# A change to a kernel

A Trainium2 kernel in Tile for eight cores. Each change is traced through the code before it is run; then its result is given, and at the end why.

## The inputs

From the reference program:

~~~python
D_MODEL = 1024
BATCH = 1
SEQ = 1024
DEPTH = 1
DEC_BATCH = 1
DEC_SEQ = 512
PAST_LEN = 128
MIX_WIDTH = D_MODEL
MLA_HEADS = 8
QK_NOPE = 64
QK_ROPE = 32
V_HEAD = 64
MLA_WIDTH = MLA_HEADS * V_HEAD
Q_LORA = 256
KV_LORA = 256
FNET_GROUPS = 4
FNET_WIDTH = MIX_WIDTH - MLA_WIDTH
FNET_GROUP_DIM = FNET_WIDTH // FNET_GROUPS
IN_COLS = Q_LORA + KV_LORA + QK_ROPE + FNET_WIDTH
D_FF = 2816
CONV_W = 3
ROPE_THETA = 10000.0
RMS_EPS = 1e-6
Q_BLOCK = 128
ATTN_SCALE = 1.0 / math.sqrt(QK_NOPE + QK_ROPE)
kernel_name = "hybrid_mla_fnet_convffn_encoder"
_drawn_inputs = setup_float32
def setup_float32(seed: int = 0) -> dict:
    key = jax.random.key(0)
    ks = jax.random.split(key, 20)
    f32 = jnp.float32
    def nrm(k, shape, fan_in):
        return jax.random.normal(k, shape, f32) * (fan_in ** -0.5)
    def gain(k, dim):
        return 1.0 + 0.02 * jax.random.normal(k, (DEPTH, dim), f32)
    return {
        "x_prompt": jax.random.normal(ks[0], (BATCH, SEQ, D_MODEL), f32),
        "x_sample": jax.random.normal(ks[1], (DEC_BATCH, DEC_SEQ, D_MODEL), f32),
        "g_pre_mix": gain(ks[2], D_MODEL),
        "w_in": nrm(ks[3], (DEPTH, D_MODEL, IN_COLS), D_MODEL),
        "g_q": gain(ks[4], Q_LORA),
        "w_uq": nrm(ks[5], (DEPTH, Q_LORA, MLA_HEADS * (QK_NOPE + QK_ROPE)), Q_LORA),
        "g_kv": gain(ks[6], KV_LORA),
        "w_ukv": nrm(ks[7], (DEPTH, KV_LORA, MLA_HEADS * (QK_NOPE + V_HEAD)), KV_LORA),
        "w_fnet": nrm(ks[8], (DEPTH, FNET_GROUPS, FNET_GROUP_DIM, FNET_GROUP_DIM), FNET_GROUP_DIM),
        "w_out": nrm(ks[9], (DEPTH, MIX_WIDTH, D_MODEL), MIX_WIDTH),
        "g_post_mix": gain(ks[10], D_MODEL),
        "g_pre_ffn": gain(ks[11], D_MODEL),
        "w_gate": nrm(ks[12], (DEPTH, D_MODEL, D_FF), D_MODEL),
        "w_up": nrm(ks[13], (DEPTH, D_MODEL, D_FF), D_MODEL),
        "conv_w": nrm(ks[14], (DEPTH, CONV_W, D_FF), CONV_W),
        "conv_b": 0.01 * jax.random.normal(ks[15], (DEPTH, D_FF), f32),
        "w_down": nrm(ks[16], (DEPTH, D_FF, D_MODEL), D_FF),
        "g_post_ffn": gain(ks[17], D_MODEL),
    }
def setup_float32(seed=0):
    import zlib
    import numpy as np
    out = dict(_drawn_inputs(seed))
    spreads = {}
    factors = {'g_pre_mix': 3.33,
     'g_q': 8.0,
     'g_kv': 8.0,
     'g_post_mix': 3.536,
     'g_pre_ffn': 3.388,
     'conv_b': 22.834,
     'g_post_ffn': 17.762}
    for name, (base, spread) in spreads.items():
        noise = np.random.default_rng([zlib.crc32(name.encode()), seed]).standard_normal(out[name].shape)
        drawn = base * np.exp(spread * noise) if base else spread * noise
        out[name] = __import__('jax').numpy.asarray(drawn.astype(out[name].dtype))
    for name, factor in factors.items():
        out[name] = (out[name] * factor).astype(out[name].dtype)
    return out
def setup_inputs():
    return {k: jnp.asarray(v).astype(jnp.bfloat16) for k, v in setup_float32(0).items()}
~~~

## The kernel

This version passes the check below.

~~~python
import math
import ml_dtypes
import numpy as np
import concourse.bass as bass
from concourse import mybir
from concourse.libnrt import PhysicalAddress, get_dma_mask_from_physical, logical_to_physical_core_id
BF = mybir.dt.bfloat16
FH = mybir.dt.float16
F32 = mybir.dt.float32
ALU = mybir.AluOpType
AF = mybir.ActivationFunctionType
AX = mybir.AxisListType
ALL = ("core_a", "core_b", "hbm")
GROUPS = [list(range(8))]
EPS = 1e-6
NF = 22
MSCALE = 256.0
def input_shard_spec():
    return {
        "x_prompt": (None, ALL, None),
        "x_sample": (None, ALL, None),
        "w_uq": (None, None, ALL),
        "w_ukv": (None, None, ALL),
    }
def _tables():
    l = np.arange(128)
    a = 2 * np.pi * (np.outer(l, l) % 128) / 128
    sc = 1 / math.sqrt(128)
    ident = np.eye(128)
    cst = np.concatenate([ident, np.cos(a) * sc, -np.sin(a) * sc], 1).astype(np.float16)
    tp = np.zeros((8, 128, 8, 256), np.float16)
    ts = np.zeros((8, 128, 8, 128), np.float16)
    for r in range(8):
        k = np.arange(r * 128, r * 128 + 128)
        s = np.arange(1024).reshape(8, 128)
        a = 2 * np.pi * ((s[:, :, None] * k) % 1024) / 1024
        tp[r, :, :, :128] = (np.cos(a) / 32).transpose(1, 0, 2)
        tp[r, :, :, 128:] = (np.sin(a) / 32).transpose(1, 0, 2)
        k = np.arange(r * 64, r * 64 + 64)
        s = np.arange(512).reshape(8, 64)
        a = 2 * np.pi * ((s[:, :, None] * k) % 512) / 512
        for h in range(2):
            ts[r, h * 64 : h * 64 + 64, :, :64] = (np.cos(a) / math.sqrt(512)).transpose(1, 0, 2)
            ts[r, h * 64 : h * 64 + 64, :, 64:] = (np.sin(a) / math.sqrt(512)).transpose(1, 0, 2)
    tp = tp.reshape(8 * 128, 2048)
    ts = ts.reshape(8 * 128, 1024)
    pos = np.arange(1024, dtype=np.float32)
    inv = 10000.0 ** (-np.arange(0, 32, 2, dtype=np.float32) / 32)
    ang = (pos[:, None] * inv[None, :]).astype(np.float32).T
    c, s = np.cos(ang), np.sin(ang)
    rope = np.concatenate([c, c, -s, s], 0).astype(np.float16)
    rope_all = rope
    rope = np.concatenate([np.concatenate([rope[:, r * 128 : r * 128 + 128], rope[:, r * 64 : r * 64 + 64]], 1) for r in range(8)], 0)
    j = np.arange(128)
    pair = (j[:, None] % 64 == j[None, :] % 64).astype(np.float32)
    return cst, tp, ts, rope, pair, rope_all
def kernel(tc, ins, outs):
    nc = tc.nc
    cst, tp, ts, rope, pair, rope_all = _tables()
    d_cst = nc.inline_tensor(cst, "t_cst")
    d_tp = nc.inline_tensor(tp, "t_tp")
    d_ts = nc.inline_tensor(ts, "t_ts")
    d_rope = nc.inline_tensor(rope, "t_rope")
    d_rall = nc.inline_tensor(rope_all, "t_rall")
    d_pair = nc.inline_tensor(pair, "t_pair")
    pid = nc.partition_id()
    V, S, G, T, Y = nc.vector, nc.scalar, nc.gpsimd, nc.tensor, nc.sync
    x_p, x_s = ins["x_prompt"][0], ins["x_sample"][0]
    w_in, w_out = ins["w_in"][0], ins["w_out"][0]
    SYNC = mybir.DependencyInfo(mybir.DependencyClass.Sync, mybir.DependencyReason.DATA)
    def after(a, b):
        tc.add_manual_dep(a.ins, b.ins.name, SYNC, reason="gate")
    PEE, ACE, DVE, PLE = mybir.EngineType.PE, mybir.EngineType.Activation, mybir.EngineType.DVE, mybir.EngineType.Pool
    with (
        tc.sbuf_pool(name="keep", bufs=1) as keep,
        tc.psum_pool(name="ps", bufs=1) as pp,
    ):
        def b1(name):
            return pp.tile([128, 512], F32, name=name, tag="b1", bufs=3)
        def b2(name):
            return pp.tile([128, 1024], F32, name=name, tag="b2", bufs=2)
        def bo(name):
            return pp.tile([128, 512], F32, name=name, tag="po", bufs=1)
        xr = keep.tile([128, 3, 512], BF, name="xr")
        gT = keep.tile([128, 108], F32, name="gT")
        gpm2 = keep.tile([128, 512], BF, name="gpm2")
        gpf2 = keep.tile([128, 512], BF, name="gpf2")
        cs = keep.tile([128, 384], FH, name="cs")
        pr = keep.tile([128, 128], F32, name="pr")
        eps = keep.tile([128, 1], F32, name="eps")
        ident = cs[:, 0:128]
        T9 = keep.tile([128, 9, 192], FH, name="T9")
        fT = keep.tile([128, 4, 192], FH, name="fT")
        x1 = keep.tile([128, 3, 512], F32, name="x1")
        h2 = keep.tile([128, 8, 196], FH, name="h2")
        hsend = keep.tile([128, 32], FH, name="hsend")
        hall = keep.tile([128, 10, 32], FH, name="hall")
        act = keep.tile([128, NF, 194], BF, name="act")
        wo = keep.tile([128, 8, 1024], BF, name="wo")
        wup = keep.tile([128, 8, 2816], BF, name="wup")
        scr = keep.tile([128, 1024], BF, name="scr")
        st = keep.tile([128, 32], F32, name="st")
        wz = keep.tile([128, 512], BF, name="wz")
        def rstd(dst, ssq, n, p=128):
            S.activation(dst, ssq, AF.Ln, scale=1.0 / n, bias=eps[0:p, :])
            S.activation(dst, dst, AF.Exp, scale=-0.5)
        def warm(n):
            d = bo("warm")
            for _ in range(n):
                T.matmul(d[:], wz[:, 0:128], wz[:], start=True, stop=True)
        with tc.sbuf_pool(name="early", bufs=1) as ea:
            xp = ea.tile([128, 1024], BF, name="xp")
            xs = ea.tile([64, 1024], BF, name="xs")
            win = ea.tile([128, 8, 1056], BF, name="win")
            gr = ea.tile([108, 128], BF, name="gr")
            wkr = ea.tile([128, 8, 64], BF, name="wkr")
            hT = ea.tile([128, 8, 192], FH, name="hT")
            lat = ea.tile([128, 4, 192], FH, name="lat")
            lqa = ea.tile([128, 8, 384], FH, name="lqa")
            lkv = ea.tile([128, 8, 384], FH, name="lkv")
            krs = ea.tile([128, 192], FH, name="krs")
            kall = ea.tile([128, 8, 192], FH, name="kall")
            qall = ea.tile([128, 8, 128], FH, name="qall")
            rpg = ea.tile([128, 1024], FH, name="rpg")
            ub = ea.tile([128, 768], FH, name="ub")
            uall = ea.tile([128, 8, 768], FH, name="uall")
            tpt = ea.tile([128, 8, 256], FH, name="tpt")
            tst = ea.tile([128, 8, 128], FH, name="tst")
            rpo = ea.tile([128, 192], FH, name="rpo")
            wq = ea.tile([128, 2, 128], BF, name="wq")
            wkv = ea.tile([128, 2, 128], BF, name="wkv")
            wf = ea.tile([128, 4, 128], BF, name="wf")
            M12 = ea.tile([128, 2, 512], FH, name="M12")
            qs = ea.tile([128, 512], FH, name="qs")
            ks = ea.tile([128, 512], FH, name="ks")
            va = ea.tile([128, 12, 65], FH, name="va")
            ones = ea.tile([128, 128], BF, name="ones")
            asrc = ea.tile([64, 8, 192], FH, name="asrc")
            GH = [ea.tile([128, 512], FH, name=f"GH{i}") for i in range(3)]
            sq = scr[:, 0:768].rearrange("p (a t) -> p a t", a=4)
            rsb = ea.tile([128, 2, 192], F32, name="rsb")
            xnp = ea.tile([128, 1024], FH, name="xnp")
            xns = ea.tile([64, 1024], FH, name="xns")
            idb = ea.tile([128, 128], BF, name="idb")
            gatet = ea.tile([128, 8], FH, name="gatet")
            rtk = ea.tile([128, 2, 192], FH, name="rtk")
            mx = ea.tile([128, 12], F32, name="mx")
            mh = ea.tile([128, 12], FH, name="mh")
            rc = ea.tile([128, 12], F32, name="rc")
            w3 = w_in.rearrange("(k p) n -> p k n", p=128)
            Y.dma_start(out=xp[:], in_=x_p)
            Y.dma_start(out=xs[:], in_=x_s)
            off = 0
            offs = {}
            Y.dma_start(out=cs[:], in_=d_cst[:, :])
            for n, cnt in (("g_pre_mix", 8), ("g_q", 2), ("g_kv", 2), ("g_pre_ffn", 8), ("conv_b", 22)):
                (Y if n == "g_pre_mix" else G).dma_start(out=gr[off : off + cnt, :], in_=ins[n][0].rearrange("(r c) -> r c", c=128))
                offs[n] = off
                off += cnt
            G.dma_start(out=gr[off : off + 66, :], in_=ins["conv_w"][0].rearrange("j (r c) -> (j r) c", c=128))
            offs["conv_w"] = off
            Y.dma_start(out=win[:, :, 256:544], in_=w3[:, :, 256:544])
            Y.dma_start(out=win[:, :, 0:256], in_=w3[:, :, 0:256])
            Y.dma_start(out=wkv[:], in_=ins["w_ukv"][0].rearrange("(c p) n -> p c n", p=128))
            Y.dma_start(out=wq[:, :, 0:96], in_=ins["w_uq"][0].rearrange("(c p) n -> p c n", p=128))
            Y.dma_start(out=rpo[64:128, :], in_=d_rope[bass.ds(pid * 64, 64), :])
            Y.dma_start(out=win[:, :, 544:1056], in_=w3[:, :, 544:1056])
            Y.dma_start(out=rpg[64:128, :], in_=d_rall[:, :])
            Y.dma_start(out=wf[:], in_=ins["w_fnet"][0].rearrange("g l d -> l g d"))
            with tc.manual_schedule(engines={PEE, ACE, DVE}):
                S.preload_act_table_set("natural_log_exp_and_others")
                V.memset(wz[:], 0.0)
                V.memset(eps[:], EPS)
                V.memset(ones[:], 1.0 / 256)
                G.memset(kall[96:128, :, :], MSCALE)
                G.memset(ks[96:128, :], MSCALE)
                G.memset(va[:, :, 64:65], 1.0)
                G.memset(act[:, :, 128:130], 0.0)
                G.memset(hall[:], 0.0)
                warm(10)
                S.activation(scr[:], xp[:], AF.Square, accum_out=st[:, 0:1])
                rstd(st[:, 0:1], st[:, 0:1], 1024)
                V.scalar_tensor_tensor(xns[:], xs[:], 1.0, xs[:], ALU.mult, ALU.mult, accum_out=st[0:64, 1:2])
                rstd(st[0:64, 1:2], st[0:64, 1:2], 1024, 64)
                V.tensor_copy(idb[:], ident)
                gps = b1("gps")
                gpsb = gps[:].bitcast(BF)
                V.tensor_scalar(xnp[:], xp[:], st[:, 0:1], None, ALU.mult)
                V.tensor_scalar(xns[:], xs[:], st[0:64, 1:2], None, ALU.mult)
                T.transpose(gpsb[:, 0:8], gr[0:8, :], idb[0:8, 0:8])
                V.tensor_copy(gT[:, 0:8], gpsb[:, 0:8])
                for xn, P, c0 in ((xnp, 128, 0), (xns, 64, 128)):
                    tps = b1("tps")
                    tv = tps[:].bitcast(FH).rearrange("p (k t) -> p k t", k=8)[:, :, 0:P]
                    for k in range(8):
                        T.transpose(tv[:, k, :], xn[:, k * 128 : (k + 1) * 128], cs[0:P, 0:P])
                    if P == 128:
                        V.tensor_tensor(hT[:, :, 0:128], tv, gT[:, 0:8].unsqueeze(2).to_broadcast([128, 8, 128]), ALU.mult)
                    else:
                        for k in range(4):
                            S.activation(hT[:, k, 128:192], tv[:, k, :], AF.Copy, scale=gT[:, k : k + 1])
                        V.tensor_tensor(hT[:, 4:8, 128:192], tv[:, 4:8, :], gT[:, 4:8].unsqueeze(2).to_broadcast([128, 4, 64]), ALU.mult)
                warm(4)
                G.tensor_copy(wkr[:, :, 0:32], win[:, :, 512:544])
                G.tensor_copy(wkr[:, :, 32:48], win[:, :, 528:544])
                G.tensor_copy(wkr[:, :, 48:64], win[:, :, 512:528])
                G.tensor_copy(wq[:, :, 96:112], wq[:, :, 80:96])
                G.tensor_copy(wq[:, :, 112:128], wq[:, :, 64:80])
                lps = {}
                def lat_mm(w, i):
                    if i == 0:
                        lps[w] = b1("pl")
                    for k in range(8):
                        T.matmul(lps[w][:, i * 192 : i * 192 + 192], win[:, k, (2 * w + i) * 128 : (2 * w + i) * 128 + 128],
                                 hT[:, k, :], start=k == 0, stop=k == 7)
                    if i == 1:
                        S.activation(sq[:, 2 * w : 2 * w + 2, :], lps[w][:, 0:384].rearrange("p (i t) -> p i t", i=2), AF.Square)
                def lat_norm(w):
                    ms = bo("ms")
                    for i in range(2):
                        T.matmul(ms[:, 0:192], ones[:], sq[:, 2 * w + i, :], start=i == 0, stop=i == 1)
                    rstd(rsb[:, w, :], ms[:, 0:192], 1)
                    for i in range(2):
                        V.scalar_tensor_tensor(lat[:, 2 * w + i, :], lps[w][:, i * 192 : i * 192 + 192],
                                               gT[:, 8 + 2 * w + i : 9 + 2 * w + i], rsb[:, w, :], ALU.mult, ALU.mult)
                gps1 = b1("gps1")
                gps1b = gps1[:].bitcast(BF)
                T.transpose(gps1b[:, 0:12], gr[0:12, :], idb[0:12, 0:12])
                V.tensor_copy(gT[:, 8:12], gps1b[:, 8:12])
            pTs, atk = {}, {}
            lkvv = lkv[:].rearrange("p r (c t) -> p r c t", c=2)
            lqav = lqa[:].rearrange("p r (c t) -> p r c t", c=2)
            def krope():
                pk = b1("pkr")
                for k in range(8):
                    T.matmul(pk[64:128, 0:192], wkr[:, k, :], hT[:, k, :], start=k == 0, stop=k == 7)
                V.tensor_tensor(rtk[64:128, 0, :], pk[64:128, 0:192], rpo[64:128, :], ALU.mult)
                V.tensor_tensor(krs[64:96, :], rtk[64:96, 0, :], rtk[96:128, 0, :], ALU.add)
            pus_ = {}
            def u_mm(k0, k1):
                if k0 == 0:
                    pus_["p"] = b2("pu")
                for k in range(k0, k1):
                    T.matmul(pus_["p"][:, 0:512], hT[:, k, 0:128], win[:, k, 544:1056], start=k == 0, stop=k == 7)
                if k1 == 8:
                    S.activation(ub[:, 0:512], pus_["p"][:, 0:512], AF.Copy)
            def us_mm():
                pus = b2("pus")
                for k in range(8):
                    for h in range(2):
                        T.matmul(pus[h * 64 : h * 64 + 64, 0:256], hT[:, k, 128:192],
                                 win[:, k, 544 + h * 256 : 800 + h * 256], start=k == 0, stop=k == 7)
                S.activation(ub[:, 512:768], pus[:, 0:256], AF.Copy)
            def gains():
                gps2 = b1("gps2")
                gps2b = gps2[:].bitcast(BF)
                T.transpose(gps2b[:, 0:108], gr[:], idb[0:108, 0:108])
                V.tensor_copy(gT[:, 12:108], gps2b[:, 12:108])
            def k_mm():
                pk = [b1("pkk"), b1("pkk")]
                for c in range(2):
                    for h in range(2):
                        T.matmul(pk[h][h * 64 : h * 64 + 64, :].rearrange("p (r t) -> p r t", r=4), wkv[:, c, 0:64],
                                 lkvv[:, h * 4 : h * 4 + 4, c, 0:128], start=c == 0, stop=c == 1)
                S.activation(kall[0:64, 0:4, 0:128], pk[0][0:64, :].rearrange("p (r t) -> p r t", r=4), AF.Copy)
                V.tensor_copy(kall[0:64, 4:8, 0:128], pk[1][64:128, :].rearrange("p (r t) -> p r t", r=4))
            def ks_mm():
                pk = b1("pks")
                for c in range(2):
                    T.matmul(pk[0:64, :].rearrange("p (r t) -> p r t", r=8), wkv[:, c, 0:64], lkvv[:, :, c, 128:192], start=c == 0, stop=c == 1)
                S.activation(ks[0:64, :], pk[0:64, :], AF.Copy)
            def v_mm():
                pvv = b2("pv")
                for r in range(8):
                    for c in range(2):
                        T.matmul(pvv[:, r * 64 : r * 64 + 64], lkvv[:, r, c, 0:128], wkv[:, c, 64:128], start=c == 0, stop=c == 1)
                S.activation(va[:, 0:8, 0:64], pvv[:, 0:512].rearrange("p (r d) -> p r d", r=8), AF.Copy)
            def vs_mm():
                pvv = b2("pvs")
                for r in range(8):
                    h = r % 2
                    for c in range(2):
                        T.matmul(pvv[h * 64 : h * 64 + 64, r // 2 * 64 : r // 2 * 64 + 64], lkvv[:, r, c, 128:192], wkv[:, c, 64:128],
                                 start=c == 0, stop=c == 1)
                S.activation(va[:, 8:12, 0:64], pvv[:, 0:256].rearrange("p (r d) -> p r d", r=4), AF.Copy)
            def q_mm(i):
                pn, pq = b1("pqn"), (bo if i == 1 else b1)("pqr")
                t = 8 if i == 2 else 4
                dst = qs if i == 2 else qall[:, 4 * i : 4 * i + 4, :].rearrange("p r t -> p (r t)")
                pos = slice(512 * (i % 2), 512 * (i % 2) + 512)
                for c in range(2):
                    rhs = lqav[:, :, c, 128:192] if i == 2 else lqav[:, 4 * i : 4 * i + 4, c, 0:128]
                    T.matmul(pq[64:128, :].rearrange("p (r t) -> p r t", r=t), wq[:, c, 64:128], rhs, start=c == 0, stop=c == 1)
                    T.matmul(pn[0:64, :].rearrange("p (r t) -> p r t", r=t), wq[:, c, 0:64], rhs, start=c == 0, stop=c == 1)
                rtq = ea.tile([128, 512], FH, name="rtq", bufs=2)
                V.tensor_tensor(rtq[64:128, :], pq[64:128, :], rpg[64:128, pos], ALU.mult)
                S.activation(dst[0:64, :], pn[0:64, :], AF.Copy)
                V.tensor_tensor(dst[64:96, :], rtq[64:96, :], rtq[96:128, :], ALU.add)
            def pass1(j):
                s1 = b2("s1")
                for h in range(2):
                    T.matmul(s1[:, h * 512 : h * 512 + 512].rearrange("p (r t) -> p r t", r=4), qall[0:96, j, :],
                             kall[0:96, h * 4 : h * 4 + 4, 0:128], start=True, stop=True)
                V.reduce_max(mx[:, j : j + 1], s1[:], AX.X)
            def pass1s(i):
                s1 = b2("s1s")
                for h in range(2):
                    T.matmul(s1[:, h * 512 : h * 512 + 512], qs[0:96, (2 * i + h) * 128 : (2 * i + h) * 128 + 128], ks[0:96, :], start=True, stop=True)
                V.reduce_max(mx[:, 8 + 2 * i : 10 + 2 * i], s1[:].rearrange("p (h k) -> p h k", h=2), AX.X)
            def m12():
                for i in range(2):
                    pm = b1("pm12")
                    T.matmul(pm[:], cs[:, 128 + i * 128 : 256 + i * 128], wf[:].rearrange("l g d -> l (g d)"), start=True, stop=True)
                    S.activation(M12[:, i, :], pm[:], AF.Copy)
            qn = lambda ch: 2 if ch < 4 else 4
            def mhs(ch):
                j = ch * 2
                V.tensor_scalar(mh[:, j : j + qn(ch)], mx[:, j : j + qn(ch)], -1.0 / MSCALE, None, ALU.mult)
            def maxrow(ch):
                pr96 = bo("pr96")
                for qt in range(qn(ch)):
                    T.matmul(pr96[96:97, qt * 128 : qt * 128 + 128], mh[:, ch * 2 + qt : ch * 2 + qt + 1], ident, start=True, stop=True, tile_position=(0, 96))
                if ch < 4:
                    S.activation(qall[96:97, 2 * ch : 2 * ch + 2, :], pr96[96:97, 0:256].rearrange("p (r t) -> p r t", r=2), AF.Copy)
                else:
                    S.activation(qs[96:97, :], pr96[96:97, :], AF.Copy)
            s2s = {}
            def pass2s_mm(i):
                s2s[i] = b2("s2s")
                for j in range(2):
                    kt = 2 * i + j
                    T.matmul(s2s[i][:, j * 512 : j * 512 + 512], ks[0:97, kt * 128 : kt * 128 + 128], qs[0:97, :], start=True, stop=True)
            def pass2s_exp(i):
                if i == 0:
                    pTs[4] = ea.tile([128, 4, 512], FH, name="pT", tag="pT", bufs=3)
                S.activation(pTs[4][:, 2 * i : 2 * i + 2, :].rearrange("p k q -> p (k q)"), s2s[i][:], AF.Exp, scale=1.0 / math.sqrt(96.0))
            def pass2(ch, i):
                if i == 0:
                    pTs[ch] = ea.tile([128, 8, 256], FH, name="pT", tag="pT", bufs=3)
                s2 = b1("s2")
                for j in range(2):
                    T.matmul(s2[:, j * 256 : j * 256 + 256].rearrange("p (r t) -> p r t", r=2), kall[0:97, 2 * i + j, 0:128],
                             qall[0:97, 2 * ch : 2 * ch + 2, :], start=True, stop=True)
                S.activation(pTs[ch][:, 2 * i : 2 * i + 2, :].rearrange("p k q -> p (k q)"), s2[:], AF.Exp, scale=1.0 / math.sqrt(96.0))
            def pv(ch):
                kn = 8 if ch < 4 else 4
                n = qn(ch)
                po = bo("po")
                for qt in range(n):
                    for kt in range(kn):
                        T.matmul(po[:, qt * 65 : qt * 65 + 65], pTs[ch][:, kt, qt * 128 : qt * 128 + 128],
                                 va[:, (8 if ch == 4 else 0) + kt, :], start=kt == 0, stop=kt == kn - 1)
                pov = po[:, 0 : n * 65].rearrange("p (q d) -> p q d", d=65)
                rcv = rc[:, ch * 2 : ch * 2 + n].unsqueeze(2)
                V.reciprocal(rcv, pov[:, :, 64:65])
                atk[ch] = ea.tile([128, n, 64], FH, name="atk", tag=f"atk{n}", bufs=6 - n)
                V.tensor_tensor(atk[ch][:], pov[:, :, 0:64], rcv.to_broadcast([128, n, 64]), ALU.mult)
            def tr(c0, c1):
                pt = bo("pt")
                tiles = [(ch, qt) for ch in range(c0, c1) for qt in range(qn(ch))]
                ptv = pt[0:64, 0 : len(tiles) * 64].bitcast(FH)
                for i, (ch, qt) in enumerate(tiles):
                    T.transpose(ptv[:, i * 128 : i * 128 + 128], atk[ch][:, qt, :], ident)
                if c0 < 4:
                    V.tensor_copy(asrc[:, 2 * c0 : 2 * c1, 0:128], ptv.rearrange("p (r t) -> p r t", t=128))
                else:
                    V.tensor_copy(asrc[:, :, 128:192], ptv.rearrange("p (r t) -> p r t", r=8))
            pgs = {}
            def fa(part, g0, g1):
                if g0 == 0:
                    pgs[part] = b1("pg")
                for g in range(g0, g1):
                    for r in range(8):
                        T.matmul(pgs[part][:, g * 128 : g * 128 + 128].rearrange("p (a t) -> p a t", a=2), uall[:, r, g * 128 : g * 128 + 128],
                                 tpt[:, r, :].rearrange("p (a t) -> p a t", a=2)[:, :, part * 64 : part * 64 + 64], start=r == 0, stop=r == 7)
            def fa_out(part):
                S.activation(GH[part][:], pgs[part][:, 0:512], AF.Copy)
            def fas(g):
                if g == 0:
                    pgs["s"] = b2("pgs")
                pg = pgs["s"]
                for r in range(8):
                    for h in range(2):
                        T.matmul(pg[:, h * 512 + g * 128 : h * 512 + g * 128 + 128], uall[h * 64 : h * 64 + 64, r, 512 + g * 128 : 640 + g * 128],
                                 tst[h * 64 : h * 64 + 64, r, :], start=r == 0, stop=r == 7)
            def fas_out():
                S.activation(GH[2][:].rearrange("p (h n) -> p h n", h=2), pgs["s"][:].rearrange("p (h n) -> p h n", h=2)[:, :, 0:256], AF.Copy)
            def fb(part):
                pf = (bo if part == 2 else b1)("pf")
                for g in range(4):
                    for i in range(2):
                        T.matmul(pf[:, g * 64 : g * 64 + 64], M12[:, i, g * 128 : g * 128 + 128], GH[part][:, g * 128 + i * 64 : g * 128 + i * 64 + 64],
                                 start=i == 0, stop=i == 1)
                V.tensor_copy(fT[:, :, part * 64 : part * 64 + 64], pf[:, 0:256].rearrange("p (g t) -> p g t", g=4))
            def a2a(c, d):
                with tc.collective(replica_groups=GROUPS, shared_outs=[T9[0:64, 1:9, c:d], T9[64:128, 0:8, c:d]], sems=1) as cc:
                    (rv,) = cc.sems
                    i1 = cc.remote_dma_broadcast_einops(T9[0:64, 1:9, c:d], asrc[:, :, c:d], remote_sem=rv, rearrange="R p S f -> S p R f")
                    i2 = cc.remote_dma_broadcast_einops(T9[64:128, 0:8, c:d], asrc[:, :, c:d], remote_sem=rv, rearrange="R p S f -> S p R f")
                    cc.wait_inc(rv, i1 + i2, acquire=[T9[:, :, c:d]])
            lh = lambda k, a, b: T9[:, 2 * k + 1, a:b] if k < 4 else fT[:, k - 4, a:b]
            A0 = (0, 64, 130)
            H0 = (1, 65, 131)
            gpre = gT[:, 12:20]
            def sq_sum(src, c):
                S.activation(scr[:, 0:512], src, AF.Square, accum_out=st[:, c : c + 1])
            def pair_sum(c, p2):
                T.matmul(p2, pr[:], st[:, c : c + 1], start=True, stop=True)
            pms, sbs, hns, tms = {}, {}, {}, {}
            def mix(g, k0, k1):
                if k0 == 0:
                    pms[g] = b1("pm")
                for k in range(k0, k1):
                    for h in range(2):
                        T.matmul(pms[g][h * 64 : h * 64 + 64, :], lh(k, g * 64, g * 64 + 64), wo[:, k, h * 512 : h * 512 + 512],
                                 start=k == 0, stop=k == 7)
            def sA(g):
                sq_sum(pms[g][:], 2 + 4 * g)
            def pA(g):
                sbs["a", g] = bo("sba")[:, 0:1]
                pair_sum(2 + 4 * g, sbs["a", g])
            def rA(g):
                rstd(st[:, 3 + 4 * g : 4 + 4 * g], sbs["a", g], 1024)
            def tA(g):
                tms[g] = ea.tile([128, 512], F32, name="tmp", bufs=2)
                V.tensor_tensor(tms[g][:], pms[g][:], gpm2[:], ALU.mult)
            def resid(g):
                V.scalar_tensor_tensor(x1[:, g, :], tms[g][:], st[:, 3 + 4 * g : 4 + 4 * g], xr[:, g, :], ALU.mult, ALU.add)
            def sB(g):
                sq_sum(x1[:, g, :], 4 + 4 * g)
            def pB(g):
                sbs["b", g] = bo("sbb")[:, 0:1]
                pair_sum(4 + 4 * g, sbs["b", g])
            def rB(g):
                rstd(st[:, 5 + 4 * g : 6 + 4 * g], sbs["b", g], 1024)
            def hnorm(g):
                hns[g] = ea.tile([128, 512], FH, name="hn", bufs=2)
                V.tensor_scalar(hns[g][:], x1[:, g, :], st[:, 5 + 4 * g : 6 + 4 * g], None, ALU.mult)
            def trans(g):
                if g == 0:
                    sbs["t"] = b2("sbt")
                tv = sbs["t"][:].bitcast(FH)[:, g * 512 : g * 512 + 512].rearrange("p (j h t) -> p j h t", j=4, h=2)
                for j in range(4):
                    T.transpose(tv[:, j].rearrange("p h t -> p (h t)"), hns[g][:, j * 128 : j * 128 + 128], ident)
                V.tensor_tensor(h2[:, :, H0[g] : H0[g] + 64].rearrange("p (h j) t -> p j h t", h=2), tv,
                                gpre.rearrange("p (h j) -> p j h", h=2).unsqueeze(3).to_broadcast([128, 4, 2, 64]), ALU.mult)
            pus2, pue = {}, {}
            def up(g, f0, f1):
                for f in range(f0, f1):
                    if f % 8 == 0:
                        pus2[g] = b1("pu2")
                    for k in range(8):
                        T.matmul(pus2[g][:, (f % 8) * 64 : (f % 8) * 64 + 64], wup[:, k, f * 128 : f * 128 + 128], h2[:, k, H0[g] : H0[g] + 64],
                                 start=k == 0, stop=k == 7)
                    pue[g, f // 8] = pus2[g]
            def upo(g, i):
                n = min(8, NF - 8 * i)
                S.activation(act[:, 8 * i : 8 * i + n, A0[g] : A0[g] + 64], pue[g, i][:, 0 : n * 64].rearrange("p (f t) -> p f t", t=64), AF.Copy)
            with tc.manual_schedule(engines={PEE, ACE, DVE, PLE}):
                with tc.collective(replica_groups=GROUPS, shared_outs=[lkv[:], kall[64:96, :, :], lqa[:], uall[:]], sems=4) as cc:
                    s_kv, s_kr, s_q, s_u = cc.sems
                    ag = "R p f -> S p R f"
                    lat_mm(1, 0)
                    lat_mm(1, 1)
                    lat_mm(0, 0)
                    lat_norm(1)
                    i_kv = cc.remote_dma_broadcast_einops(lkv[:], lat[:, 2:4, :].rearrange("p c t -> p (c t)"), remote_sem=s_kv, repeat=ag)
                    lat_mm(0, 1)
                    krope()
                    i_kr = cc.remote_dma_broadcast_einops(kall[64:96, :, :], krs[64:96, :], remote_sem=s_kr, repeat=ag)
                    lat_norm(0)
                    i_q = cc.remote_dma_broadcast_einops(lqa[:], lat[:, 0:2, :].rearrange("p c t -> p (c t)"), remote_sem=s_q, repeat=ag)
                    u_mm(0, 8)
                    us_mm()
                    i_u = cc.remote_dma_broadcast_einops(uall[:], ub[:], remote_sem=s_u, repeat=ag)
                    cc.wait_inc(s_kv, i_kv, acquire=[lkv[:]])
                    cc.wait_inc(s_kr, i_kr, acquire=[kall[64:96, :, :]])
                    G.tensor_copy(ks[64:96, :].rearrange("p (r t) -> p r t", r=8), kall[64:96, :, 128:192])
                    gains()
                    m12()
                    k_mm()
                    ks_mm()
                    v_mm()
                    vs_mm()
                    cc.wait_inc(s_q, i_q, acquire=[lqa[:]])
                    q_mm(0)
                    q_mm(1)
                    warm(3)
                    cc.wait_inc(s_u, i_u, acquire=[uall[:]])
                gate1 = G.tensor_copy(gatet[:, 0:1], uall[:, 7, 0:1])
                wup3 = ins["w_up"][0].rearrange("(k p) n -> p k n", p=128)
                after(Y.dma_start(out=tpt[:].rearrange("p r k -> p (r k)"), in_=d_tp[bass.ds(pid * 128, 128), :]), gate1)
                after(Y.dma_start(out=tst[:].rearrange("p r k -> p (r k)"), in_=d_ts[bass.ds(pid * 128, 128), :]), gate1)
                after(Y.dma_start(out=wo[:], in_=w_out.rearrange("(k p) n -> p k n", p=128)), gate1)
                gm = ins["g_post_mix"]
                gf = ins["g_post_ffn"]
                after(Y.dma_start(out=pr[:], in_=d_pair[:, :]), gate1)
                for h in range(2):
                    after(Y.dma_start(out=xr[h * 64 : h * 64 + 64, 0:2, :], in_=x_p[:, h * 512 : h * 512 + 512].rearrange("(g t) n -> t g n", t=64)), gate1)
                    after(Y.dma_start(out=xr[h * 64 : h * 64 + 64, 2, :], in_=x_s[:, h * 512 : h * 512 + 512]), gate1)
                    after(Y.dma_start(out=gpm2[h * 64 : h * 64 + 64, :], in_=gm[0:1, h * 512 : h * 512 + 512].to_broadcast([64, 512])), gate1)
                for c in range(2):
                    after(Y.dma_start(out=wup[:, :, c * 256 : c * 256 + 256], in_=wup3[:, :, c * 256 : c * 256 + 256]), gate1)
                pass1(0)
                pass1(1)
                mhs(0)
                warm(2)
                pass1(2)
                warm(2)
                maxrow(0)
                pass1(3)
                mhs(1)
                pass2(0, 0)
                pass2(0, 1)
                pass1(4)
                pass2(0, 2)
                pass2(0, 3)
                maxrow(1)
                pass1(5)
                mhs(2)
                pass2(1, 0)
                pass2(1, 1)
                pv(0)
                pass1(6)
                maxrow(2)
                pass2(1, 2)
                pass2(1, 3)
                pass1(7)
                mhs(3)
                pass2(2, 0)
                pass2(2, 1)
                pv(1)
                q_mm(2)
                pass2(2, 2)
                pass2(2, 3)
                maxrow(3)
                fa(0, 0, 1)
                pass1s(0)
                pass2(3, 0)
                pass2(3, 1)
                pv(2)
                pass2(3, 2)
                pass2(3, 3)
                tr(0, 2)
                fa(0, 1, 2)
                pv(3)
                tr(2, 4)
                pass1s(1)
                mhs(4)
                a2a(0, 128)
                gate2 = G.tensor_copy(gatet[:, 1:2], T9[:, 4, 0:1])
                wups = []
                for c in range(2, 11):
                    wups.append(Y.dma_start(out=wup[:, :, c * 256 : c * 256 + 256], in_=wup3[:, :, c * 256 : c * 256 + 256]))
                    after(wups[-1], wups[-4] if len(wups) > 3 else gate2)
                for h in range(2):
                    after(Y.dma_start(out=gpf2[h * 64 : h * 64 + 64, :], in_=gf[0:1, h * 512 : h * 512 + 512].to_broadcast([64, 512])), wups[-2])
                fa(0, 2, 4)
                maxrow(4)
                fa_out(0)
                fa(1, 0, 1)
                mix(0, 0, 4)
                fb(0)
                pass2s_mm(0)
                pass2s_exp(0)
                mix(0, 4, 8)
                sA(0)
                pass2s_mm(1)
                pass2s_exp(1)
                fa(1, 1, 2)
                tA(0)
                pA(0)
                rA(0)
                resid(0)
                fa(1, 2, 3)
                pv(4)
                sB(0)
                fa(1, 3, 4)
                fa_out(1)
                tr(4, 5)
                a2a(128, 192)
                mix(1, 0, 4)
                fb(1)
                fas(0)
                pB(0)
                rB(0)
                mix(1, 4, 8)
                hnorm(0)
                sA(1)
                fas(1)
                fas_out()
                trans(0)
                tA(1)
                pA(1)
                rA(1)
                resid(1)
                mix(2, 0, 4)
                fb(2)
                up(0, 0, 2)
                sB(1)
                mix(2, 4, 8)
                pB(1)
                rB(1)
                sA(2)
                hnorm(1)
                up(0, 2, 6)
                tA(2)
                pA(2)
                rA(2)
                resid(2)
                up(0, 6, 8)
                upo(0, 0)
                trans(1)
                up(0, 8, 13)
                sB(2)
                pB(2)
                rB(2)
                hnorm(2)
                up(0, 13, 16)
                upo(0, 1)
                up(0, 16, NF)
                upo(0, 2)
                S.preload_act_table_set("gelu_apprx_tanh_and_others")
                trans(2)
                for g in (1, 2):
                    for i in range(3):
                        up(g, 8 * i, min(NF, 8 * i + 8))
                        upo(g, i)
        with tc.sbuf_pool(name="late", bufs=1, reuse_waits="tile") as la:
            wga = la.tile([128, 8, 2816], BF, name="wga")
            wga3 = ins["w_gate"][0].rearrange("(k p) n -> p k n", p=128)
            for c in range(11):
                wups.append(Y.dma_start(out=wga[:, :, c * 256 : c * 256 + 256], in_=wga3[:, :, c * 256 : c * 256 + 256]))
                after(wups[-1], wups[-4])
            wd = la.tile([128, NF, 1024], BF, name="wd")
            wd3 = ins["w_down"][0].rearrange("(f p) n -> p f n", p=128)
            for f in range(0, NF, 2):
                wups.append(Y.dma_start(out=wd[:, f : f + 2, :], in_=wd3[:, f : f + 2, :]))
                after(wups[-1], wups[-4])
            hs = hsend[:].rearrange("p (k e) -> p k e", e=4)
            for e, c in enumerate((1, 128, 131, 194)):
                G.tensor_copy(hs[:, :, e : e + 1], h2[:, :, c : c + 1])
            with tc.collective(replica_groups=GROUPS, shared_outs=[hall[:, 1:9, :]], sems=1) as cc:
                (rv,) = cc.sems
                inc = cc.remote_dma_broadcast_einops(hall[:, 1:9, :], hsend[:], remote_sem=rv, repeat="R p f -> S p R f")
                cc.wait_inc(rv, inc, acquire=[hall[:]])
            hv = hall[:].rearrange("p r (k e) -> p r k e", e=4)
            for c, d, e in ((0, 0, 1), (129, 2, 0), (130, 0, 3), (195, 2, 2)):
                V.tensor_copy(h2[:, :, c : c + 1], hv[:, bass.ds(pid + d, 1), :, e : e + 1].rearrange("p r k e -> p (r k) e"))
            cw = lambda j, f: gT[:, offs["conv_w"] + j * 22 + f : offs["conv_w"] + j * 22 + f + 1]
            cb = lambda f: gT[:, offs["conv_b"] + f : offs["conv_b"] + f + 1]
            o0 = outs[0][0].rearrange("(r g t) n -> g t r n", g=2, t=64)
            o1 = outs[1][0].rearrange("(r t) n -> t r n", t=64)
            cvs, ges = {}, {}
            def gate_a(f):
                pg2 = (bo if f % 4 == 3 else b1)("pg2")
                for k in range(8):
                    T.matmul(pg2[:, 0:196], wga[:, k, f * 128 : f * 128 + 128], h2[:, k, :], start=k == 0, stop=k == 7)
                cv = cvs[f] = la.tile([128, 194], F32, name="cv", bufs=3)
                S.activation(cv[:], pg2[:, 1:195], AF.Identity, scale=cw(1, f), bias=cb(f))
                V.scalar_tensor_tensor(cv[:], pg2[:, 0:194], cw(0, f), cv[:], ALU.mult, ALU.add)
                V.scalar_tensor_tensor(cv[:], pg2[:, 2:196], cw(2, f), cv[:], ALU.mult, ALU.add)
            def gate_b(f):
                ge = la.tile([128, 194], BF, name="ge", bufs=3)
                S.activation(ge[:], cvs[f][:], AF.Gelu_apprx_tanh)
                G.tensor_tensor(act[:, f, :], ge[:], act[:, f, :], ALU.mult)
            with tc.manual_schedule(engines={PEE, ACE, DVE}):
                for f in range(NF):
                    gate_a(f)
                    if f:
                        gate_b(f - 1)
                gate_b(NF - 1)
                S.preload_act_table_set("natural_log_exp_and_others")
                pds = {}
                def down(g, f0, f1):
                    if f0 == 0:
                        pds[g] = b2("pd")
                    for f in range(f0, f1):
                        for h in range(2):
                            T.matmul(pds[g][h * 64 : h * 64 + 64, 0:512], act[:, f, A0[g] : A0[g] + 64], wd[:, f, h * 512 : h * 512 + 512],
                                     start=f == 0, stop=f == NF - 1)
                def finish(g):
                    pd = pds[g]
                    tmp = la.tile([128, 512], F32, name="tmp", bufs=2)
                    yb = la.tile([128, 2, 256], BF, name="yb", bufs=3)
                    c = 14 + 2 * g
                    p2 = bo("p2")
                    sq_sum(pd[:, 0:512], c)
                    pair_sum(c, p2[:, 0:1])
                    rstd(st[:, c + 1 : c + 2], p2[:, 0:1], 1024)
                    ya = wup[:].rearrange("p k n -> p (k n)")[:, g * 4096 : g * 4096 + 4096].rearrange("p (c r n) -> p c r n", r=8, c=2)
                    V.tensor_tensor(tmp[:], pd[:, 0:512], gpf2[:], ALU.mult)
                    for i in range(2):
                        n = slice(i * 256, i * 256 + 256)
                        V.scalar_tensor_tensor(yb[:, i, :], tmp[:, n], st[:, c + 1 : c + 2], x1[:, g, n], ALU.mult, ALU.add)
                    with tc.collective(replica_groups=GROUPS, shared_outs=[ya], sems=2, stream=f"y{g}") as cc:
                        for arm in tc.SwitchCoreId([mybir.EngineType.Pool]):
                            rank = arm.logical % 8
                            base = arm.logical - rank
                            phys = [logical_to_physical_core_id(base + q, arm.node_id_4, trn_type="TRN2") for q in range(8)]
                            to = PhysicalAddress.from_phys(phys[0], node_id=arm.node_id_4)
                            masks = [get_dma_mask_from_physical(q, phys[0]) for q in phys]
                            for i in range(2):
                                cc.remote_dma(ya[:, i, rank, :], yb[:, i, :], remote_sem=cc.sems[i], pid=to.pnc, routing_id=to.rid, dma_engine_mask=masks[rank])
                            if rank == 0:
                                for i in range(2):
                                    cc.wait_inc(cc.sems[i], sum(bin(m).count("1") for m in masks), acquire=[ya[:, i]])
                    for i in range(2):
                        for h in range(2):
                            a0 = h * 512 + i * 256
                            Y.dma_start(out=(o0[g] if g < 2 else o1)[:, :, a0 : a0 + 256], in_=ya[h * 64 : h * 64 + 64, i])
                down(0, 0, NF)
                down(1, 0, 4)
                finish(0)
                down(1, 4, NF)
                down(2, 0, 4)
                finish(1)
                down(2, 4, NF)
                finish(2)
~~~

## The check

Each version is built for the chip and then run in the instruction-level simulator with its race detector on. The run must end, and the outputs must be finite and agree with the reference within bounds. A version can fail by a data race, a semaphore race, a deadlock, NaN or inf, wrong values, a read of memory that it has not written, or a refusal by the build. The simulator fills memory that was never written with NaN and refuses most reads of bytes that still belong to an earlier tile. Tile gives a tile its slot at its first write; tiles of one tag take their slots in the order in which the code first writes them, while other ready work may be reordered; a deadlock over slots is found when the kernel is built.

## Change 1, to the kernel above

~~~diff
--- before.py
+++ after.py
@@ -104,10 +104,10 @@
         def rstd(dst, ssq, n, p=128):
             S.activation(dst, ssq, AF.Ln, scale=1.0 / n, bias=eps[0:p, :])
             S.activation(dst, dst, AF.Exp, scale=-0.5)
-        def warm(n):
-            d = bo("warm")
+        def warm(n, bank=bo):
+            d = bank("warm")
             for _ in range(n):
-                T.matmul(d[:], wz[:, 0:128], wz[:], start=True, stop=True)
+                T.matmul(d[:, 0:512], wz[:, 0:128], wz[:], start=True, stop=True)
         with tc.sbuf_pool(name="early", bufs=1) as ea:
             xp = ea.tile([128, 1024], BF, name="xp")
             xs = ea.tile([64, 1024], BF, name="xs")
@@ -292,10 +292,20 @@
                     rhs = lqav[:, :, c, 128:192] if i == 2 else lqav[:, 4 * i : 4 * i + 4, c, 0:128]
                     T.matmul(pq[64:128, :].rearrange("p (r t) -> p r t", r=t), wq[:, c, 64:128], rhs, start=c == 0, stop=c == 1)
                     T.matmul(pn[0:64, :].rearrange("p (r t) -> p r t", r=t), wq[:, c, 0:64], rhs, start=c == 0, stop=c == 1)
-                rtq = ea.tile([128, 512], FH, name="rtq", bufs=2)
-                V.tensor_tensor(rtq[64:128, :], pq[64:128, :], rpg[64:128, pos], ALU.mult)
-                S.activation(dst[0:64, :], pn[0:64, :], AF.Copy)
-                V.tensor_tensor(dst[64:96, :], rtq[64:96, :], rtq[96:128, :], ALU.add)
+                rtq = ea.tile([128, 512], FH, name="rtq", bufs=3)
+                if i == 0:
+                    V.tensor_tensor(rtq[64:128, :], pq[64:128, :], rpg[64:128, pos], ALU.mult)
+                    S.activation(dst[0:64, :], pn[0:64, :], AF.Copy)
+                else:
+                    qraw = ea.tile([128, 512], F32, name="qraw", bufs=2)
+                    S.activation(qraw[64:128, :], pq[64:128, :], AF.Copy)
+                    G.tensor_tensor(rtq[64:128, :], qraw[64:128, :], rpg[64:128, pos], ALU.mult)
+                    S.activation(dst[0:64, :], pn[0:64, :], AF.Copy)
+                qadd[i] = (dst[64:96, :], rtq)
+            qadd = {}
+            def q_add(i):
+                dst, rtq = qadd[i]
+                V.tensor_tensor(dst, rtq[64:96, :], rtq[96:128, :], ALU.add)
             def pass1(j):
                 s1 = b2("s1")
                 for h in range(2):
@@ -484,8 +494,10 @@
                     vs_mm()
                     cc.wait_inc(s_q, i_q, acquire=[lqa[:]])
                     q_mm(0)
+                    q_add(0)
                     q_mm(1)
-                    warm(3)
+                    q_mm(2)
+                    warm(1, b2)
                     cc.wait_inc(s_u, i_u, acquire=[uall[:]])
                 gate1 = G.tensor_copy(gatet[:, 0:1], uall[:, 7, 0:1])
                 wup3 = ins["w_up"][0].rearrange("(k p) n -> p k n", p=128)
@@ -516,6 +528,7 @@
                 pass2(0, 2)
                 pass2(0, 3)
                 maxrow(1)
+                q_add(1)
                 pass1(5)
                 mhs(2)
                 pass2(1, 0)
@@ -530,12 +543,10 @@
                 pass2(2, 0)
                 pass2(2, 1)
                 pv(1)
-                q_mm(2)
                 pass2(2, 2)
                 pass2(2, 3)
                 maxrow(3)
                 fa(0, 0, 1)
-                pass1s(0)
                 pass2(3, 0)
                 pass2(3, 1)
                 pv(2)
@@ -544,6 +555,8 @@
                 tr(0, 2)
                 fa(0, 1, 2)
                 pv(3)
+                q_add(2)
+                pass1s(0)
                 tr(2, 4)
                 pass1s(1)
                 mhs(4)
@@ -556,31 +569,30 @@
                 for h in range(2):
                     after(Y.dma_start(out=gpf2[h * 64 : h * 64 + 64, :], in_=gf[0:1, h * 512 : h * 512 + 512].to_broadcast([64, 512])), wups[-2])
                 fa(0, 2, 4)
-                maxrow(4)
                 fa_out(0)
                 fa(1, 0, 1)
                 mix(0, 0, 4)
+                maxrow(4)
                 fb(0)
+                fa(1, 1, 2)
+                mix(0, 4, 8)
+                sA(0)
+                tA(0)
                 pass2s_mm(0)
                 pass2s_exp(0)
-                mix(0, 4, 8)
-                sA(0)
                 pass2s_mm(1)
-                pass2s_exp(1)
-                fa(1, 1, 2)
-                tA(0)
                 pA(0)
                 rA(0)
+                pass2s_exp(1)
                 resid(0)
-                fa(1, 2, 3)
+                fa(1, 2, 4)
+                fa_out(1)
+                sB(0)
+                mix(1, 0, 4)
                 pv(4)
-                sB(0)
-                fa(1, 3, 4)
-                fa_out(1)
+                fb(1)
                 tr(4, 5)
                 a2a(128, 192)
-                mix(1, 0, 4)
-                fb(1)
                 fas(0)
                 pB(0)
                 rB(0)
~~~

### Trace

1. Hunks, in order.
 - `warm(n, bank=bo)`: the bank is chosen by argument, and the matmul writes `d[:, 0:512]`.
 - `q_mm`: `rtq` goes to `bufs=3`. For i = 1 and 2, `qraw` (F32, 2 slots) is filled by ScalarE and multiplied on GpSimd. The final add moves to `q_add(i)` through the dict `qadd`.
 - Collective block: `q_add(0)` follows `q_mm(0)`, `q_mm(2)` joins it, and `warm(3)` becomes `warm(1, b2)`.
 - `q_add(1)` is placed after `maxrow(1)` and before `pass1(5)`.
 - The old `q_mm(2)` and the early `pass1s(0)` are removed.
 - `q_add(2)` and `pass1s(0)` are placed after `pv(3)`.
 - Tail: `maxrow(4)`, `pass2s_*`, `fa(1,..)`, `tA`, `sB`, `mix(1,0,4)`, `pv(4)` and `fb(1)` are reordered.

2. `warm`. With `bo` the tile is [128,512], so `d[:, 0:512]` is the whole tile. With `b2` it is [128,1024], and columns 0..511 are the first bank, 2048 bytes. One matmul therefore stays in one bank. The two `b2` slots were last used by `pv` and `pvs`, each read by one ScalarE copy that stands earlier in the code, so the slot comes free. The tile is never read.

3. Space, since `qraw` adds 2 x 2048 bytes and `rtq` adds 1024. Tiles are rounded up to 32 bytes per partition.
 - keep: xr 3072, gT 448, gpm2 and gpf2 2048, cs 768, pr 512, eps 32, T9 3456, fT 1536, x1 6144, h2 3136, hsend 64, hall 640, act 8544, wo 16384, wup 45056, scr 2048, st 128, wz 1024. Sum: 95040.
 - early, fixed tiles: xp and xs 4096, win 16896, gr 256, wkr 1024, hT 3072, lat 1536, lqa and lkv 12288, krs 384, kall 3072, qall 2048, rpg 2048, ub 1536, uall 12288, tpt 4096, tst 2048, rpo 384, wq and wkv 1024, wf 1024, M12 2048, qs and ks 2048, va 1568, ones 256, asrc 3072, GH 3072, rsb 1536, xnp and xns 4096, idb 256, gatet 32, rtk 768, mx, mh and rc 160. Sum: 88032.
 - early, rotating tiles: rtq 3072, pT 12288, atk 2048, tmp 4096, hn 2048, qraw 4096. Sum: 27648.
 - Total 95040 + 88032 + 27648 = 210720. The Trainium skill's SBUF page gives 224 KiB less a 16 KiB descriptor scratch, which is about 208 KiB. The sum fits with about 2,100 bytes over, and padding to 128 bytes instead adds about 670.

4. New operands in `q_mm`. `G.tensor_tensor(rtq[64:128, :], qraw[64:128, :], rpg[64:128, pos], ALU.mult)` has all three operands in SBUF, so the ban on GpSimd touching PSUM is respected; PSUM is read by `S.activation(qraw[64:128, :], pq[64:128, :], AF.Copy)`. `rpg[64:128, :]` is loaded whole from `d_rall`. `pos` is 512..1023 for i = 1 and 0..511 for i = 2, inside 1024 columns. `qadd = {}` runs before any call of `q_mm`. Names and operands hold.

5. Slots in the collective block. `q_mm(0)` takes two `b1`, `q_mm(1)` one `b1` and `po`, `q_mm(2)` two `b1`: five tiles over three slots. ScalarE empties them in order: pn0, pq1, pn1, pq2, pn2. VectorE empties pq0. None of these reads needs a later matmul. The three `rtq` tiles have a slot each, so a late `q_add` cannot block a multiply. `i_u` is issued before the waits, and the new Pool multiplies stand between `s_q` and `s_u`, needing only local work. No cycle appears.

6. Who writes the rope rows of the queries, partitions 64..95? Formerly `V.tensor_tensor(dst[64:96, :], ...)` stood inside `q_mm`. Now only `q_add(i)` writes them.
 - i = 0: `dst` covers `qall[:, 0:4, :]`, and `q_add(0)` runs at once, so `pass1(0)` to `pass1(3)` are served.
 - i = 2: `qs[64:96]` is written by `q_add(2)`, followed by `pass1s(0)`, `pass1s(1)`, then `pass2s_mm`. Served.
 - i = 1: `dst` covers `qall[:, 4:8, :]`, partitions 64..95, written at `q_add(1)`.

7. Does every reader of `qall` slots 4..7 come after `q_add(1)`? The new order reads: `pass1(3)`, `mhs(1)`, `pass2(0, 0)`, `pass2(0, 1)`, `pass1(4)`, `pass2(0, 2)`, `pass2(0, 3)`, `maxrow(1)`, `q_add(1)`, `pass1(5)`. So `pass1(4)` comes before it. Its stationary operand is `qall[0:96, j, :]` with j = 4: partitions 0..95 of slot 4. Partitions 0..63 are written by `S.activation(dst[0:64, :], pn[0:64, :], AF.Copy)` in `q_mm(1)`. Partitions 64..95 of that slot have no writer yet.

8. Could something else have filled them, or could the scheduler move the add forward? `maxrow` writes only partition 96. No memset touches `qall`, and no collective names it. Tile draws dependencies from program order, so a write traced after the read becomes a write-after-read edge: `q_add(1)` is made to wait for `pass1(4)`. PE and DVE are also under `manual_schedule`. The read is thus certainly of unwritten bytes, which the simulator holds as NaN. `qall` is one `bufs=1` tile in the first SBUF pool built after `keep`, so no earlier data covers it.

9. Consequence: all 1024 columns of that `s1` contract over 32 NaN rows. `reduce_max` puts NaN in `mx[:, 4]`, `mhs(2)` reads `mx[:, 4:6]`, `maxrow(2)` puts it in `qall[96:97, 4, :]`, and `pass2(2, i)` takes the exponent of it. The slot 4 half of chunk 2's outputs would be ruined after the read itself.

10. Remaining places. `b1` in the tail: pg1, pm0 and pf are three live tiles, with pg0 freed by `fa_out(0)`. pm0 is released by `sA(0)` and `tA(0)`, then pm1 and the second pf follow. `po` passes through maxrow(4), sba, po, pt and sbb, each emptied before the next needs it; `rA(0)` depends only on `pA(0)`. `pass2s_exp(1)` precedes `pv(4)`, and `pv(4)` precedes `tr(4, 5)` and `a2a(128, 192)`. No fault is seen there.

11. The build should go through: space fits and no slot cycle shows. The first fault met at run time, on every schedule, is `pass1(4)` reading `qall[64:96, 4, :]` before `q_add(1)` writes it. NaN downstream is its effect, so the forecast is a read of never-written memory.

Verdict before the run: it reads memory that it has not written, or goes out of bounds (chance of passing: 3 in 100).

### Result

The version read memory that it had not written, or went out of bounds.

~~~text
concourse.bass_interp.WorkerFailure: Worker process crashed during simulation: 1 (exit code 1), 2 (exit code 1), 3 (exit code 1), 4 (exit code 1), 5 (exit code 1), 6 (exit code 1), 7 (exit code 1), 8 (exit code 1)
Worker 1 raised RuntimeError: Attempt to read data for sbuf tensor qall_140 (id: 36) accessed memory that's partially uninitialized
(The other workers' errors are in this exception's `raised`, and on stderr.)
~~~

## Trying a fix

Step 7 found it: the message's `qall_140` is the tile `qall`, and "partially uninitialized" fits `pass1(4)` reading `qall[0:96, 4, :]` with rows 64..95 unwritten. A repair must put `q_add(1)` before `pass1(4)`. Just before it keeps the add deferred; `q_add(0)` and `q_add(2)` already precede their readers.

~~~diff
--- before.py
+++ after.py
@@ -525,9 +525,9 @@
                 pass2(0, 0)
                 pass2(0, 1)
+                q_add(1)
                 pass1(4)
                 pass2(0, 2)
                 pass2(0, 3)
                 maxrow(1)
-                q_add(1)
                 pass1(5)
                 mhs(2)
~~~

`q_add(1)` now writes rows 64..95 of slots 4 to 7 before their first reader, which waits for it. It needs only `rtq`, made by the Pool multiply in the collective block, so no cycle arises. No tile or byte is added. The remaining risk is a fault in the reordered tail that the early stop hid; a recount finds at most three live `b1`, two `b2` and one `po` tile there. Chance of passing: 88 in 100.

The patched version passed the check.

The run confirms that `q_add(1)` ahead of `pass1(4)` is enough for the check, which the reordered tail passes too; the patched version was not run on a chip. This cures the fault, since the rows are now written before they are read. It gives up part of the delay of `q_add(1)`: VectorE reaches it before the `reduce_max` of `pass1(4)`, and there it needs the result of the Pool multiply.

## Why change 1 failed

The deciding rule is that a read needs a writer earlier in program order: dependencies follow the traced order, so an add traced later waits for the read instead of feeding it. The rule comes from the order of the code, and both runs agree with it. In the passing kernel the add stood inside `q_mm(1)`, ahead of every `pass1`.

A chip would meet the fault too: the scores of `pass1(4)` would contract over whatever SBUF held in 32 rows, and the maximum that `pass2(2, i)` subtracts for slot 4 would come from them.

The trace in hindsight. The forecast was right. Step 7 decided it, by listing the order from `pass1(3)` to `pass1(5)`; step 8 closed the escape through reordering.

One number is false: step 3 says that padding to 128 bytes "adds about 670". Over the tiles that it lists the padding adds 736 bytes, which still fits in the roughly 2,100 left, so nothing turned on it. The tile count and the order of emptying in step 5 hold.

Step 3 takes its budget of about 208 KiB from the Trainium skill's SBUF page; the build did accept the space. The first run also settles that no slot deadlock was found in building. The tail reordering in step 10 passed with the patched version.

To carry over. When a write is split out of a helper and placed later, list for each index every reader of those rows, and check that the moved call stands before the first one in program order.
